# A change to a kernel

A Trainium2 kernel in raw Bass. Each change is traced through the code before it is run; then its result is given, and at the end why.

## The inputs

From the reference program:

~~~python
D_MODEL = 2048
BATCH = 1
SEQ = 512
DEPTH = 1
HEAD_DIM = 64
D_RWKV = 1024
D_FOX = D_MODEL - D_RWKV
H_RWKV = D_RWKV // HEAD_DIM
H_FOX = D_FOX // HEAD_DIM
D_DECAY_LORA = 64
D_AAA_LORA = 64
D_GATE_LORA = 160
D_FF = 4 * D_MODEL
D_PLE = 256
Q_BLOCK = 128
NORM_EPS = 1e-6
GN_EPS = 64e-5
N_SHIFT = 3 * D_RWKV + D_DECAY_LORA + D_AAA_LORA + D_GATE_LORA
D_IN = N_SHIFT + 3 * D_FOX + H_FOX
RWKV_SPLITS = [D_RWKV, 2 * D_RWKV, 3 * D_RWKV, 3 * D_RWKV + D_DECAY_LORA, 3 * D_RWKV + D_DECAY_LORA + D_AAA_LORA]
FOX_SPLITS = [D_FOX, 2 * D_FOX, 3 * D_FOX]
kernel_name = "hybrid_rwkv7_fox_parallel_heads"
_drawn_inputs = setup_inputs
def setup_inputs(seed: int = 0) -> dict:
    key = jax.random.key(seed)
    ks = jax.random.split(key, 32)
    f32 = jnp.float32
    def nrm(k, shape, scale):
        return jax.random.normal(k, shape, f32) * scale
    L = DEPTH
    return {
        "x": nrm(ks[0], (BATCH, SEQ, D_MODEL), 1.0),
        "p": nrm(ks[1], (DEPTH, BATCH, SEQ, D_PLE), 1.0),
        "norm_mix": 1.0 + nrm(ks[2], (L, D_MODEL), 0.02),
        "w_in": nrm(ks[3], (L, D_MODEL, D_IN), D_MODEL ** -0.5),
        "mu_shift": 0.5 + nrm(ks[4], (L, N_SHIFT), 0.1),
        "w0": nrm(ks[5], (L, D_RWKV), 0.5),
        "w2": nrm(ks[6], (L, D_DECAY_LORA, D_RWKV), D_DECAY_LORA ** -0.5),
        "a0": nrm(ks[7], (L, D_RWKV), 0.1),
        "a2": nrm(ks[8], (L, D_AAA_LORA, D_RWKV), D_AAA_LORA ** -0.5),
        "g2": nrm(ks[9], (L, D_GATE_LORA, D_RWKV), D_GATE_LORA ** -0.5),
        "k_k": 0.85 + nrm(ks[10], (L, D_RWKV), 0.02),
        "k_a": 1.0 + nrm(ks[11], (L, D_RWKV), 0.02),
        "r_k": nrm(ks[12], (L, H_RWKV, HEAD_DIM), 0.1),
        "gn_w": 1.0 + nrm(ks[13], (L, D_RWKV), 0.02),
        "gn_b": nrm(ks[14], (L, D_RWKV), 0.02),
        "b_f": 3.0 + nrm(ks[15], (L, H_FOX), 1.0),
        "q_norm": 1.0 + nrm(ks[16], (L, HEAD_DIM), 0.02),
        "k_norm": 1.0 + nrm(ks[17], (L, HEAD_DIM), 0.02),
        "w_out": nrm(ks[18], (L, D_MODEL, D_MODEL), D_MODEL ** -0.5),
        "norm_mlp": 1.0 + nrm(ks[19], (L, D_MODEL), 0.02),
        "w_ff1": nrm(ks[20], (L, D_MODEL, D_FF), D_MODEL ** -0.5),
        "w_ff2": nrm(ks[21], (L, D_FF, D_MODEL), D_FF ** -0.5),
        "norm_ple": 1.0 + nrm(ks[22], (L, D_MODEL), 0.02),
        "w_ple_gate": nrm(ks[23], (L, D_MODEL, D_MODEL), D_MODEL ** -0.5),
        "w_ple_proj": nrm(ks[24], (L, D_PLE, D_MODEL), D_PLE ** -0.5),
        "norm_final": 1.0 + nrm(ks[25], (D_MODEL,), 0.02),
    }
def setup_inputs(seed=0):
    import zlib
    import numpy as np
    out = dict(_drawn_inputs(seed))
    spreads = {}
    factors = {'norm_mix': 3.358,
     'a0': 2.994,
     'k_k': 200.0,
     'k_a': 5.58,
     'gn_w': 58.112,
     'gn_b': 62.768,
     'q_norm': 32.492,
     'k_norm': 37.654,
     'norm_mlp': 11.604,
     'norm_ple': 200.0,
     'norm_final': 20.369,
     'p': 8.0,
     'w_ple_gate': 8.0,
     'w_ple_proj': 8.0}
    for name, (base, spread) in spreads.items():
        noise = np.random.default_rng([zlib.crc32(name.encode()), seed]).standard_normal(out[name].shape)
        drawn = base * np.exp(spread * noise) if base else spread * noise
        out[name] = __import__('jax').numpy.asarray(drawn.astype(out[name].dtype))
    for name, factor in factors.items():
        out[name] = (out[name] * factor).astype(out[name].dtype)
    return out
~~~

## The kernel

This version passes the check below. Parts that the changes do not touch are left out, as marked.

~~~python
import numpy as np
from contextlib import ExitStack
import concourse.bass as bass
from concourse import mybir
F32 = mybir.dt.float32
F32R = mybir.dt.float32r
ALU = mybir.AluOpType
ACT = mybir.ActivationFunctionType
AX = mybir.AxisListType
P = 128
D = 2048
T = 512
KT = D // P
HD = 64
# ... lines 15 to 20 stand in the diff
N_SHIFT = 3 * DR + 64 + 64 + 160
EPS = 1e-6
GN_EPS = 64e-5
UK = KT // 2
NEG = -1e30
AGAIN = {"tile_scaled": ("narrow_hi_ready", 1), "sums_made": ("fox_split_too", 4), "mix_hi_ready": ("x_sums_taken", 1),
         "mix_split": ("narrow_split", 1), "part_landed0": ("x_landed0", 64), "part_landed1": ("x_landed1", 64), "part_landed2": ("r_landed", 128),
         "hidden_landed0": ("x_landed2", 64), "hidden_landed1": ("x_landed3", 64), "hidden_landed2": ("first_landed", 32),
         "hidden_landed3": ("once_landed", 160), "h2_landed0": ("kin_landed", 128), "h2_landed1": ("h_rest_landed", 16), "weight_sums_made": ("state_ready", 8),
         "products_taken": ("f_prepared", 1), "hidden_summed": ("odd_ready", 1), "hidden_relu": ("f_log", 1), "hidden_squared": ("f_exp", 1),
# ... lines 31 to 37 stand in the diff
Z_LEAD = 3
DECAY = float(np.exp(-0.5))
# ... lines 40 to 76 left out
def build(nc, x, p, norm_mix, w_in, mu_shift, w0, w2, a0, a2, g2, k_k, k_a, r_k, gn_w, gn_b, b_f, q_norm,
# ... lines 78 to 80 left out
    def sg(name):
        name = AGAIN[name][0] if name in AGAIN else name
        if name not in sems:
            sems[name] = ctx.enter_context(nc.semaphore(name))
        return sems[name]
    def past(name):
        return AGAIN[name][1]
    def sb(name, shape, where, dt=F32):
        n = 4
        for s in shape[1:]:
            n *= s
        t = nc.alloc_sbuf_tensor_at(name, shape, dt, offset=where[0])
        where[0] += (n + 63) // 64 * 64
        return t
    top = [(nc.sbuf_base + 63) // 64 * 64]
    base = top[0]
# ... lines 97 to 107 left out
    rstd = sb("rstd", [P, T], top)
    row_at = [top[0]]
    sumsq = sb("sumsq", [P, T], top)
    sq = sb("sq", [P, 2, T], top)
    ev = sb("ev", [P, 2, T], top)
# ... lines 113 to 122 left out
    acc_pair = nc.alloc_psum_tensor("acc", [P, 2, T], F32)
    acc = [acc_pair[:, i, :] for i in range(2)]
# ... lines 125 to 127 left out
    def dram(name, shape):
        return nc.dram_tensor(name, shape, F32, kind="Internal").ap()
    z_d = dram("z_d", (Z_TILES, P, T))
    zo_d = dram("zo_d", (48, T))
    h_d = dram("h_d", (KT, P, T))
    ab_d = dram("ab_d", (P, NC, 4, NPAIR, C))
    v_d = dram("v_d", (NC, P, NPAIR, C))
    bonus_d = dram("bonus_d", (NPAIR, P, T))
# ... lines 136 to 142 stand in the diff
            ("r_k", r_k, 8), ("gn_w", gn_w, 8), ("gn_b", gn_b, 8)]
# ... lines 144 to 282 left out
    HT = T // 2
    UNITS = 7
    PAIRS = FF // (2 * P)
    RING = 3 * PAIRS // 4
    STEPS = PAIRS + RING
    NJ = UK - 1
# ... lines 289 to 292 left out
    grown_part = sb("grown_part", [P, 2, T], [sums_at])
# ... lines 294 to 303 left out
    h2 = sb("h2", [P, KT, T], [base])
    stream = sb("hidden", [P, KT, 2, T], [base + 32 * 1024], F32R)
# ... lines 306 to 311 stand in the diff
    staged = [staged_all[:, n, :, :] for n in (0, 1, 4, 5)]
# ... lines 313 to 317 left out
    A11, A12, S1, S2, S3, S4, A22 = range(UNITS)
# ... lines 319 to 335 left out
    M_FF = M_OUT + KT
    M_FF2 = M_FF + STEPS * UNITS // 2
    M_GATE = M_FF2 + KT
# ... lines 339 to 345 stand in the diff
        if slot == NJ:
            return mix_last[:, u0:u0 + n, c]
        if i is None:
            return mix[:, u0:u0 + n, slot, c]
        return mix[:, u0:u0 + n, bass.ds(i + slot, 1), c].rearrange("p u a t -> p (u a) t")
    def ring_parts(u, c):
        return mix[:, u, :, c], mix_last[:, u, c]
    raw_turned = [0]
# ... lines 354 to 362 left out
    with nc.Block() as block:
        @block.sync
        def _(sp):
# ... lines 366 to 525 left out
            def load_second_parts(t, which):
                p, m = PAIRS + t, t % UK
                sums_made, turn = ((3, 1), (4, 5), (3, 5))[which]
# ... lines 529 to 542 left out
            def fill(n):
                u = FILL_TURN[n]
                sp.wait_ge(sg("unit_done"), FIRST + 2 + UNITS * (PAIRS - 1) + n + 1)
                if n >= 4:
                    sp.wait_ge(sg(f"refill_landed{n % 4}"), past(f"refill_landed{n % 4}") + 32)
                sp.dma_start(ring_parts(u, slice(HT, T))[0].bitcast(F32), hidden_block(u, slice(0, NJ))).then_inc(sg(f"refill_landed{n % 4}"), 16)
                sp.dma_start(mix_last[:, u:u + 1, HT:T].bitcast(F32), hidden_block(u, slice(NJ, UK))).then_inc(sg(f"refill_landed{n % 4}"), 16)
            def refill(t, b):
# ... lines 551 to 553 left out
                    sp.wait_ge(sg(f"refill_landed{b}"), past(f"refill_landed{b}") + FILLED[b])
# ... lines 555 to 569 stand in the diff
            fill(0)
            load_second_parts(0, 2)
            load_second_parts(0, 1)
# ... lines 573 to 585 stand in the diff
                        sp.wait_ge(sg("hidden_stored"), past("hidden_stored") + 16 * RING)
                        sp.wait_ge(sg("sums_stored"), past("sums_stored") + 16 * RING)
# ... lines 588 to 593 left out
                if t:
# ... lines 595 to 601 stand in the diff
                    refill(t, 3)
            def load_staged(q):
                if q < 4:
# ... lines 605 to 611 stand in the diff
            for q in range(4):
# ... lines 613 to 648 left out
        def _(pe):
# ... lines 650 to 813 left out
            def grown(dst, lhs, rhs, a, b, lv):
                for j in range(H):
                    for q in range(2):
                        for g in range(2):
                            i, o = heads[q ^ (g & a)], heads[q ^ (g & b)]
                            last = mm(low(dst[g])[o, j, :], lhs(i, g * H + j), rhs(i, g * H + j),
                                      start=lv == 1 and j == 0, stop=lv > 1 or j == H - 1, skip_group_check=lv > 1)
                return last
# ... lines 822 to 835 left out
            def turn(dst, src):
# ... lines 837 to 918 left out
            with nc.Fori(0, NC - 1, engines=bass.OrderedEngineSet([pe.engine]), hint_back_edge=True, head_slot={pe.engine: 0}) as c:
# ... lines 920 to 924 left out
                taken, turns = value(10 * c + 12), value(3 * c + 2)
# ... lines 926 to 939 left out
                turns = value(3 * c + 3)
# ... lines 941 to 1051 left out
            def seven_products(i, p):
                for u, (_, x, dst, fresh) in enumerate(pair_order(p)):
                    wh, wl = slots[slot_of[u]]
                    pe.wait_ge(sg("w_split"), i * UNITS + (FIRST + UNITS * p + max(turn_of(p, v) for v in range(u + 1)) + 3))
# ... lines 1056 to 1058 left out
                    elif u == 6:
                        pe.wait_ge(sg("hidden_summed"), i + (past("hidden_summed") + p))
                    else:
# ... lines 1062 to 1079 stand in the diff
            seven_products(0, 0)
# ... lines 1081 to 1141 left out
        def _(act):
# ... lines 1143 to 1162 left out
            def fold(hi, gain, f, n, b, gains=True):
                act.wait_ge(sg("h_ready"), n + 1)
                if gains:
                    A(hi[:, bass.ds(f, 1), :], h2[:, bass.ds(f, 1), :], ACT.Copy, scale=pc(gain, f)).then_inc(sg("operand_hi_ready"), 1)
                act.wait_ge(sg("squares_summed"), n + 1)
                settled()
                A(sq[:, b:b + 1, :], h2[:, bass.ds(f, 1), :], ACT.Square).then_inc(sg("squares_ready"), 1)
# ... lines 1170 to 1194 left out
            def stage(m, count, outer=0, body=None, between=None):
                with act.Fori(0, count // 2) as i:
                    for b in range(2):
                        next_units(i, m + b, outer, None if b else between)
                        if body:
                            body(i, b)
# ... lines 1201 to 1432 left out
                    what(n)
# ... lines 1434 to 1440 stand in the diff
                act.wait_ge(sg("squares_summed"), f + (KT + 1))
                settled()
                A(sq[:, b:b + 1, :], h[:, bass.ds(f, 1), :], ACT.Square).then_inc(sg("squares_ready"), 1)
            def mix_his(i, j0, which):
                def to(u0, n):
                    return mix_last[:, u0:u0 + n, 0:HT] if j0 == NJ else mix[:, u0:u0 + n, bass.ds(i + j0, 1), 0:HT].rearrange("p u a t -> p (u a) t")
                if which == "A1":
                    act.wait_ge(sg("tile_scaled"), i * 2 + (past("tile_scaled") + 2 * j0 + 2))
                    A(to(A11, 2), ev[:, :, 0:HT], ACT.Copy).then_inc(sg("mix_hi_ready"), 1)
# ... lines 1450 to 1478 left out
            def product_hi(i, p, u):
                weights = pair_order(p)[u][0]
                for n, w in enumerate((b11, b21, b22)):
                    if weights is w:
                        act.wait_ge(sg(f"part_landed{n}"), i * (16 if p < PAIRS else 32) + (past(f"part_landed{n}") + 16 * (p + 1 + max(p + 1 - PAIRS, 0))))
                for n, w in enumerate((bt1, bt2, bt3, bt4)):
                    if weights is w:
                        act.wait_ge(sg("weight_sums_made"), i * 4 + (past("weight_sums_made") + 4 * p + n + 1))
                if copied(p, u):
                    if p or u > 3:
                        act.wait_ge(sg("w_split"), i * UNITS + (FIRST + UNITS * p + (COPY_FREE if p > 1 else COPY_FREE_EARLY)[u] + 3))
                    A(copies[copy_of[u]].bitcast(F32R), weights, ACT.Copy)
                freed = FIRST + 2 + UNITS * p + (u - 2 if u < 3 else u - 6 if u == 3 else u - 3)
                if p == 0 and u < 4:
# ... lines 1493 to 1516 stand in the diff
            mix_his(0, NJ, "A12")
            product_hi(0, 0, 2)
# ... lines 1519 to 1525 left out
            for u in range(5):
                product_hi(0, 1, u)
            store_hidden(0, 0)
# ... lines 1529 to 1543 stand in the diff
                for hi, src in zip(ring_parts(u, slice(0, HT)), ring_parts(u, slice(HT, T))):
                    last = A(hi, src.bitcast(F32), ACT.Copy)
                last.then_inc(sg("refill_hi_ready"), 1)
            def refill_hi(i, t, b):
                u, n = BATCHES[b]
                act.wait_ge(sg(f"refill_landed{b}"), i * 16 + (past(f"refill_landed{b}") + FILLED[b] + 16 * (t + 1)))
                turn = None if t % UK == NJ else i
                A(ring(u, n, t % UK, slice(0, HT), turn), ring(u, n, t % UK, slice(HT, T), turn).bitcast(F32), ACT.Copy).then_inc(sg("refill_hi_ready"), 1)
            def second_his(i, t):
# ... lines 1553 to 1560 stand in the diff
                refill_hi(i, t - 1, 3)
                for u in range(5, UNITS):
# ... lines 1563 to 1572 left out
            product_hi(0, PAIRS, 2)
# ... lines 1574 to 1580 stand in the diff
            refill_hi(0, 0, 0)
            for g in range(RING // UK):
# ... lines 1583 to 1587 left out
            def first_hidden(q):
                act.wait_ge(sg(f"hidden_landed{q % 4}"), past(f"hidden_landed{q % 4}") + 16 * (q // 4 + 1))
                act.wait_ge(sg("unit_done"), FIRST + 2 + UNITS * (STEPS - 1) + free_after[q] + 1)
# ... lines 1591 to 1594 left out
            hi_unit(0, 0, M_FF2, early=1)
            first_hidden(4)
# ... lines 1597 to 1603 stand in the diff
                act.wait_ge(sg("p_transposed"), 1)
# ... lines 1605 to 1608 left out
            def gated(i, b):
                act.wait_ge(sg("gate_scaled"), 2 * i + (b + 1))
                A(gt[:, b, :], ev[:, b, :], ACT.Sigmoid).then_inc(sg("gate_ready"), 1)
# ... lines 1612 to 1642 left out
        def _(dve):
# ... lines 1644 to 1671 left out
            def fold(hi, lo, gain, f, n):
                dve.wait_ge(sg("operand_hi_ready"), n + 1)
                V.scalar_tensor_tensor(lo[:, bass.ds(f, 1), :], h2[:, bass.ds(f, 1), :], pc(gain, f), hi[:, bass.ds(f, 1), :].bitcast(F32),
                                       ALU.mult, ALU.subtract).then_inc(sg("operand_split"), 1)
# ... lines 1676 to 1684 left out
            def stage(m, count, outer=0, body=None, early=None, between=None):
                with dve.Fori(0, count // 2) as i:
                    for b in range(2):
                        if b:
                            next_units(i, m + b, outer)
                        else:
                            next_units(i, m, outer, early, between)
                        dve.wait_ge(sg("unit_done"), i * 4 + outer * 2 + (2 + Z_ODD + 2 * (m + b + 1)))
                        body(i, b)
            def take_x(f, b):
                dve.wait_ge(sg("x_transposed"), f + 5)
                V.tensor_copy(h[:, bass.ds(f, 1), :], bank[1 + b][:, :].rearrange("p (a t) -> p a t", a=1)).then_inc(sg("h_ready"), 1)
# ... lines 1697 to 1708 left out
                    V.tensor_tensor(nw_lo[:, :, :], nw[:, :, :], nw_hi[:, :, :].bitcast(F32), ALU.subtract).then_inc(sg("narrow_split"), 1)
# ... lines 1710 to 1720 left out
                V.tensor_tensor(ev[:, b, :], acc[b][:, :], rstd[:, :], ALU.mult).then_inc(sg("acc_taken"), 1)
# ... lines 1722 to 1730 left out
                            V.tensor_tensor(ev[:, b, :], acc[b][:, :], rstd[:, :], ALU.mult).then_inc(sg("acc_taken"), 1)
# ... lines 1732 to 1748 left out
                    V.tensor_scalar(f3[:, :], f1[:, :], -1.0, None, ALU.mult).then_inc(sg("c_ready"), 1)
# ... lines 1750 to 1994 left out
                    dve.sem_inc(sg("operand_split"), UK)
                dve.wait_ge(sg("operand_hi_ready"), KT + UK + k + 1)
                V.tensor_tensor(a_lo[k], y_all[:, k, :], a_hi[k].bitcast(F32), ALU.subtract).then_inc(sg("operand_split"), 1)
# ... lines 1998 to 2020 left out
            def grow_tile(i, j, b):
                dve.wait_ge(sg("unit_done"), i * 2 + (OUT_U + 2 * j + b + 3))
                grow(i + j, b)
                dve.wait_ge(sg("acc_taken"), i * 2 + (M_OUT + 2 * j + b + 3))
                dve.sem_inc(sg("h_ready"), 1)
            def mix_los(i, j0, which):
                def half(u0, n, c):
                    if which == "A11":
                        return row_hi[:, c].rearrange("p (a t) -> p a t", a=1)
                    return mix_last[:, u0:u0 + n, c] if j0 == NJ else mix[:, u0:u0 + n, bass.ds(i + j0, 1), c].rearrange("p u a t -> p (u a) t")
# ... lines 2031 to 2036 stand in the diff
            lo_unit(1, OUT_U + 1)
            def out_pair(i, j0, last=()):
# ... lines 2039 to 2047 left out
            def product_lo(i, p, u):
                weights = pair_order(p)[u][0]
                hi, lo = slots[slot_of[u]]
                dve.wait_ge(sg("w_hi_ready"), i * UNITS + (FIRST + UNITS * p + turn_of(p, u) + 1))
                V.tensor_tensor(lo, weights, copies[copy_of[u]] if copied(p, u) else hi.bitcast(F32), ALU.subtract).then_inc(sg("w_split"), 1)
# ... lines 2053 to 2058 left out
            def take_first(i, p):
                await_product(i, p, 0)
                if p == 0:
                    dve.wait_ge(sg("sums_made"), past("sums_made") + 4 * NJ + 3)
                    dve.wait_ge(sg("mix_split"), past("mix_split") + 4 * NJ + 3)
                V.reduce_sum(first_sum, halves_of(bank[0]), AX.X).then_inc(sg("products_taken"), 1)
            def sum_11(i, p):
# ... lines 2066 to 2072 stand in the diff
                V.tensor_tensor(ev[:, 0, 0:HT], bank[1][:, HT:T], ev[:, 0, 0:HT], ALU.add).then_inc(sg("products_taken"), 1)
            def take_16(i, p, n, u):
# ... lines 2075 to 2089 left out
            def sum_21(i, p):
                await_product(i, p, 6)
                then(V.tensor_tensor(ev[:, 0, HT:T], bank[3][:, 0:HT], sum_167, ALU.add))
                V.tensor_tensor(ev[:, 0, HT:T], bank[3][:, HT:T], ev[:, 0, HT:T], ALU.add).then_inc(sg("hidden_summed"), 1)
            def begin_pair(i, p):
# ... lines 2095 to 2097 left out
                product_lo(i, p, 5)
# ... lines 2099 to 2111 stand in the diff
            take_first(0, 0)
            product_lo(0, 0, 3)
# ... lines 2114 to 2117 left out
            dve.wait_ge(sg("mix_split"), past("mix_split") + 4 * NJ + 4)
# ... lines 2119 to 2146 left out
            def fill_lo(n):
                u = FILL_TURN[n]
# ... lines 2149 to 2160 stand in the diff
                take_167(i, p - 1, 4)
                sum_22(i, p - 1)
# ... lines 2163 to 2182 stand in the diff
            fill_lo(0)
            product_lo(0, PAIRS, 0)
            sum_12(0, PAIRS - 1)
# ... lines 2186 to 2203 stand in the diff
                with dve.Fori(0, UK - 2) as i:
# ... lines 2205 to 2208 left out
            def first_lo(q):
                dve.wait_ge(sg("operand_hi_ready"), 2 * KT + 2 * q + 2)
                V.tensor_tensor(stream[:, 2 * q:2 * q + 2, 1, :], staged[q % 4], stream[:, 2 * q:2 * q + 2, 0, :].bitcast(F32),
                                ALU.subtract).then_inc(sg("operand_split"), 2)
            raw_turned[0] = 1
            dve.wait_ge(sg("w_split"), FIRST + 2 + UNITS * STEPS)
            dve.sem_inc(sg("acc_taken"), M_FF2 - M_FF)
# ... lines 2216 to 2223 left out
            lo_unit(1, Z_ODD + 2 * M_FF2 + 1)
            first_lo(4)
# ... lines 2226 to 2243 stand in the diff
                invert_root(2)
            def ple_unit(n, b):
                dve.wait_ge(sg("ple_hi_ready"), n + 1)
                V.tensor_tensor(pw_lo[:, b, :, :], pw[:, b, :, :], pw_hi[:, b, :, :].bitcast(F32), ALU.subtract).then_inc(sg("ple_split"), 1)
            def gated(i, b):
                n = 2 * i + b
                dve.wait_ge(sg("unit_done"), i * 4 + (2 + Z_ODD + 2 * (M_GATE + b + 1)))
                V.tensor_tensor(ev[:, b, :], acc[b][:, :], rstd[:, :], ALU.mult).then_inc(sg("acc_taken"), 1)
                dve.wait_ge(sg("acc_taken"), 2 * i + (M_GATE + b + 3))
# ... lines 2253 to 2257 left out
                V.tensor_tensor(h2[:, bass.ds(n, 1), :], h2[:, bass.ds(n, 1), :], gt[:, b:b + 1, :], ALU.add).then_inc(sg("h_ready"), 1)
# ... lines 2259 to 2284 left out
        def _(pool):
            G = nc.gpsimd
            pool.sem_inc(sg("squares_summed"), 2 + KT)
            G.memset(prow[:, :, :], 0.0).then_inc(sg("cleared"), 1)
            def sums(n):
# ... lines 2290 to 2292 left out
                def add(i, b):
# ... lines 2294 to 2337 left out
                load_tile(i, n, v_in[:, :], "fv_landed")
                store_tile(i, n + 1)
                load_tile(i, n + 1, rin[:, 1:], "rin_landed")
# ... lines 2341 to 2350 left out
            load_tile(i, n, v_in[:, :], "fv_landed")
            store_tile(i, n + 1)
            load_tile(i, n + 1, rin[:, 1:], "rin_landed")
# ... lines 2354 to 2386 left out
            pool.wait_ge(sg("n_ready"), 5 * NC)
            pool.wait_ge(sg("sumsq_spread"), 1)
            G.memset(sumsq[:, :], 0.0).then_inc(sg("cleared"), 1)
            pool.wait_ge(sg("cleared"), 9)
            def add_square(i, b):
                pool.wait_ge(sg("squares_ready"), 2 * i + (KT + b + 1))
                G.tensor_tensor(sumsq[:, :], sumsq[:, :], sq[:, b, :], ALU.add).then_inc(sg("squares_summed"), 1)
                pool.wait_ge(sg("squares_summed"), 2 * i + (KT + b + 3))
            def sum_tiles(i, j=0):
# ... lines 2396 to 2401 stand in the diff
                G.tensor_tensor(s2, s1, a11, ALU.subtract).then_inc(sg("sums_made"), 1)
                pool.wait_ge(sg("sums_made"), i * 4 + (past("sums_made") + 4 * j + 3))
                G.tensor_tensor(s4, a12, s2, ALU.subtract).then_inc(sg("sums_made"), 1)
            def sum_weights(i, p, which):
# ... lines 2406 to 2438 left out
            def sum_hidden(i, k):
                a11, a21, a12, a22 = sq[:, 0, 0:HT], sq[:, 0, HT:T], sq[:, 1, 0:HT], sq[:, 1, HT:T]
                s1, s2, s3, s4 = (hidden_sums[:, n, :] for n in range(4))
                made = past("hidden_sums_made") + 4 * k
                pool.wait_ge(sg("hidden_squared"), i + (past("hidden_squared") + k + 1))
                if k or not isinstance(i, int):
                    pool.wait_ge(sg("sums_stored"), i * 16 + (past("sums_stored") + 16 * k))
                G.tensor_tensor(s1, a21, a22, ALU.add).then_inc(sg("hidden_sums_made"), 1)
                G.tensor_tensor(s3, a11, a21, ALU.subtract).then_inc(sg("hidden_sums_made"), 1)
                pool.wait_ge(sg("hidden_sums_made"), i * 4 + (made + 1))
# ... lines 2449 to 2504 stand in the diff
_INS = ["x", "p", "norm_mix", "w_in", "mu_shift", "w0", "w2", "a0", "a2", "g2", "k_k", "k_a", "r_k", "gn_w", "gn_b",
        "b_f", "q_norm", "k_norm", "w_out", "norm_mlp", "w_ff1", "w_ff2", "norm_ple", "w_ple_gate", "w_ple_proj",
# ... lines 2507 to 2520 left out
~~~

## The check

Each version is built for the chip and then run in the instruction-level simulator with its race detector on. The run must end, and the outputs must be finite and agree with the reference within bounds. A version can fail by a data race, a semaphore race, a deadlock, NaN or inf, wrong values, a read of memory that it has not written, or a refusal by the build. The simulator fills memory that was never written with NaN and refuses most reads of bytes that still belong to an earlier tile.

## Change 1, to the kernel above

~~~diff
--- before.py
+++ after.py
@@ -15,6 +15,7 @@
 DR = 1024
 NPAIR = DR // P
 FF = 4 * D
+RING_SLOTS = 3 * FF // (8 * P)
 DPLE = 256
 C = 64
 NC = T // C
@@ -31,7 +32,8 @@
          "hidden_stored": ("narrow_landed", 32), "h_stored_again": ("chunk_landed", 256),
          "sums_stored": ("c_stored", 16), "hidden_sums_made": ("fox_split_too", 36), "refill_landed0": ("early_landed", 144), "refill_landed1": ("output_landed", 224),
          "refill_landed2": ("side_landed", 512), "refill_landed3": ("parameters_landed", 304), "refill_hi_ready": ("x_sums_taken", 34),
-         "refilled": ("narrow_split", 34), "grown": ("n_ready", 40), "rows_moved": ("chunk_landed", 384)}
+         "filled": ("narrow_split", 34), "refilled": ("n_ready", 40), "rows_moved": ("chunk_landed", 384),
+         "rows_grown": ("c_ready", 1), "grown_landed0": ("fv_landed", 128), "grown_landed1": ("rin_landed", 128)}
 Z_TILES = 50
 Z_PAIR = 6
 Z_COLUMNS = (DR, N_SHIFT, N_SHIFT + DR, N_SHIFT + 2 * DR, 0, 2 * DR)
@@ -136,7 +138,9 @@
     fox_d = dram("fox_d", (NPAIR, P, T))
     c_d = dram("c_d", (2 * NPAIR, T))
     hid_d = dram("hid_d", (FF // (2 * P), P, 2, T))
-    hid_sums_d = dram("hid_sums_d", (FF // (2 * P), P, 4, T // 2))
+    hid_sums_d = dram("hid_sums_d", (RING_SLOTS, P, 4, T // 2))
+    grown_d = dram("grown_d", (KT, P, T))
+    grown_v = grown_d.rearrange("k p t -> p k t")
     h_v = h_d.rearrange("k p t -> p k t")
     rows = [("norm_mix", norm_mix, 16), ("norm_mlp", norm_mlp, 16), ("norm_ple", norm_ple, 16),
             ("norm_final", norm_final, 16), ("w0", w0, 8), ("a0", a0, 8), ("k_k", k_k, 8), ("k_a", k_a, 8),
@@ -306,6 +310,7 @@
     g_hi_all = sb("g_hi_all", [P, KT, T], [base + 96 * 1024], F32R)
     g_lo_all = sb("g_lo_all", [P, KT, T], [base + 128 * 1024], F32R)
     hidden_sums = sb("hidden_sums", [P, 4, HT], [base + 162 * 1024])
+    rows_y = sb("rows_y", [P, KT, T], [base + 128 * 1024])
     row_pair_of = (sumsq, tmp)
     g_hi, g_lo = ([t[:, k, :] for k in range(KT)] for t in (g_hi_all, g_lo_all))
     staged_all = sb("staged", [P, 6, 2, T], [base + 130 * 1024])
@@ -339,7 +344,7 @@
     FIRST = Z_ODD + 2 * M_FF
     SKIPPED = STEPS * UNITS // 2
     FILL_TURN = (A11, A12, S2, S1, S3, S4, A22)
-    FILLS_OF_POOL = (2, 3)
+    FILLS_OF_POOL = (3, 5)
     BATCHES = ((A11, 2), (S1, 2), (S3, 2), (A22, 1))
     FILLED = (64, 64, 64, 32)
     def ring(u0, n, slot, c, i=None):
@@ -555,15 +560,17 @@
                 sp.wait_ge(sg("unit_done"), FIRST + 2 + UNITS * (PAIRS + t) + (2, 4, 6, 7)[b])
                 src = (hid_d[k, :, :, 0:HT], hid_sums_d[k, :, 0:2, :], hid_sums_d[k, :, 2:4, :], hid_d[k, :, 1:2, HT:T])[b]
                 sp.dma_start(ring(u, n, t % UK, slice(HT, T)).bitcast(F32), src).then_inc(sg(f"refill_landed{b}"), 16)
+            def moved(t):
+                return past("rows_moved") + 32 * t + 32 * max(t - UK, 0)
             def load_rows(t):
-                sp.wait_ge(sg("rows_moved"), past("rows_moved") + 64 * t)
+                sp.wait_ge(sg("rows_moved"), moved(t))
                 for b in range(2):
-                    sp.dma_start(row_pair_of[b][:, :], h_d[2 * (t % UK) + b]).then_inc(sg("rows_moved"), 16)
+                    sp.dma_start(row_pair_of[b][:, :], grown_d[2 * (t % UK) + b]).then_inc(sg("rows_moved"), 16)
             def store_rows(t):
-                sp.wait_ge(sg("grown"), past("grown") + len(FILLS_OF_POOL) + 3 * (t + 1))
-                sp.wait_ge(sg("rows_moved"), past("rows_moved") + 64 * t + 32)
+                sp.wait_ge(sg("rows_grown"), past("rows_grown") + 2 * (t + 1))
+                sp.wait_ge(sg("rows_moved"), moved(t) + (32 if t >= UK else 0))
                 for b in range(2):
-                    sp.dma_start(h_d[2 * (t % UK) + b], row_pair_of[b][:, :]).then_inc(sg("rows_moved"), 16)
+                    sp.dma_start(grown_d[2 * (t % UK) + b], row_pair_of[b][:, :]).then_inc(sg("rows_moved"), 16)
             sp.wait_ge(sg("hidden_stored"), past("hidden_stored") + 16 * UK)
             sp.wait_ge(sg("sums_stored"), past("sums_stored") + 16 * UK)
             load_second_parts(0, 0)
@@ -573,13 +580,12 @@
             fill(1)
             fill(2)
             fill(3)
+            fill(4)
             load_second_parts(1, 0)
-            fill(4)
             fill(5)
+            fill(6)
             load_second_parts(1, 2)
             load_second_parts(1, 1)
-            fill(6)
-            load_rows(0)
             for t in range(RING):
                 if t < RING - 1:
                     if t == 0:
@@ -595,7 +601,7 @@
                     store_rows(t - 1)
                 if t < RING - 1:
                     refill(t, 1)
-                if t:
+                if t >= UK:
                     load_rows(t)
                 if t < RING - 1:
                     refill(t, 2)
@@ -605,7 +611,7 @@
                     sp.wait_ge(sg("weight_sums_made"), past("weight_sums_made") + 4 * STEPS)
                     sp.wait_ge(sg("w_split"), FIRST + UNITS * (STEPS - 1) + 3 + 3)
                     sp.wait_ge(sg("hidden_stored"), past("hidden_stored") + 16 * PAIRS)
-                    sp.wait_ge(sg("sums_stored"), past("sums_stored") + 16 * (PAIRS - 1))
+                    sp.wait_ge(sg("sums_stored"), past("sums_stored") + 16 * RING)
                 else:
                     sp.wait_ge(sg("operand_split"), 2 * KT + 2 * (q - 3))
                 sp.dma_start(staged[q % 4], hid_d[RING + q]).then_inc(sg(f"hidden_landed{q % 4}"), 16)
@@ -1062,18 +1068,18 @@
                         pe.wait_ge(sg("products_taken"), i * 6 + (past("products_taken") + 6 * (p - 1) + (5, 2, 7, 6, 9, 10)[u]))
                     if p == PAIRS:
                         if u in FILLS_OF_POOL:
-                            pe.wait_ge(sg("grown"), past("grown") + FILLS_OF_POOL.index(u) + 1)
+                            pe.wait_ge(sg("refilled"), past("refilled") + FILLS_OF_POOL.index(u) + 1)
                         else:
-                            pe.wait_ge(sg("refilled"), past("refilled") + (1, 2, 0, 0, 3, 4, 5)[u])
+                            pe.wait_ge(sg("filled"), past("filled") + (1, 2, 3, 0, 4, 0, 5)[u])
                     elif p > PAIRS and u % 2 == 0:
-                        pe.wait_ge(sg("refilled"), i * 4 + (past("refilled") + UNITS - len(FILLS_OF_POOL) + 4 * (p - PAIRS - 1) + u // 2 + 1))
+                        pe.wait_ge(sg("refilled"), i * 4 + (past("refilled") + len(FILLS_OF_POOL) + 4 * (p - PAIRS - 1) + u // 2 + 1))
                     if p == 1 and u == 1:
                         pe.wait_ge(sg("mean_square_ready"), 2)
                     for j in range(UK):
                         if p == 0 and u == 0 and j == 0:
                             pe.wait_ge(sg("mix_split"), past("mix_split") + 4 * (NJ - 1) + 1)
                         if p == 0 and j == NJ:
-                            pe.wait_ge(sg("mix_split"), past("mix_split") + 4 * NJ + (1, 2, 3, 4, 4, 4, 5)[u])
+                            pe.wait_ge(sg("mix_split"), past("mix_split") + 4 * NJ + (-1, 2, 3, 4, 4, 4, 5)[u])
                         mm(dst[:, :], wh[:, j, :], mixed(x, j, p < PAIRS), start=fresh and j == 0, stop=False, skip_group_check=True)
                         last = mm(dst[:, 0:HT], wl[:, j, :], mixed(x, j, p < PAIRS)[:, 0:HT], start=False, stop=j == NJ, skip_group_check=True)
                     last.then_inc(sg("unit_done"), 1)
@@ -1434,7 +1440,13 @@
             def scale_tile(i, f0, b):
                 f = i * 2 + (f0 + b) if not isinstance(i, int) else f0 + b
                 act.wait_ge(sg("h_ready"), f + (KT + 1))
-                act.wait_ge(sg("mix_split"), i * 4 + (past("mix_split") + 4 * (f0 // 2)))
+                if f0 < 2 * NJ:
+                    act.wait_ge(sg("mix_split"), i * 4 + (past("mix_split") + 4 * (f0 // 2)))
+                elif b:
+                    act.wait_ge(sg("mix_split"), past("mix_split") + 4 * NJ)
+                else:
+                    act.wait_ge(sg("mix_split"), past("mix_split") + 4 * (NJ - 1) + 1)
+                    act.wait_ge(sg("sums_made"), past("sums_made") + 4 * NJ)
                 A(ev[:, b:b + 1, :], h[:, bass.ds(f, 1), :], ACT.Copy, scale=pc("norm_mlp", f)).then_inc(sg("tile_scaled"), 1)
             def square_tile(i, f0, b):
                 f = i * 2 + (f0 + b) if not isinstance(i, int) else f0 + b
@@ -1493,24 +1505,25 @@
                     freed = FIRST + min(u + 1, 2)
                 act.wait_ge(sg("unit_done"), i * UNITS + freed)
                 A(slots[slot_of[u]][0], weights, ACT.Copy).then_inc(sg("w_hi_ready"), 1)
-            def store_hidden(i, p):
+            def store_hidden(i, p, sums=True):
                 act.wait_ge(sg("hidden_summed"), i + (past("hidden_summed") + p + 1))
                 if p:
                     act.wait_ge(sg("hidden_stored"), i * 16 + (past("hidden_stored") + 16 * p))
-                    act.wait_ge(sg("hidden_sums_made"), i * 4 + (past("hidden_sums_made") + 4 * p))
+                    if sums:
+                        act.wait_ge(sg("hidden_sums_made"), i * 4 + (past("hidden_sums_made") + 4 * p))
                 A(sq[:, :, :], ev[:, :, :], ACT.Relu).then_inc(sg("hidden_relu"), 1)
                 act.wait_ge(sg("hidden_relu"), i + (past("hidden_relu") + p + 1))
                 A(sq[:, :, :], sq[:, :, :], ACT.Square).then_inc(sg("hidden_squared"), 1)
                 act.wait_ge(sg("hidden_squared"), i + (past("hidden_squared") + p + 1))
                 act.dma_start(hid_d[bass.ds(i + p, 1), :, :, :].rearrange("a p b t -> (a p) b t"), sq[:, :, :]).then_inc(sg("hidden_stored"), 16)
-                if p:
+                if p and sums:
                     act.dma_start(hid_sums_d[bass.ds(i + (p - 1), 1), :, :, :].rearrange("a p b t -> (a p) b t"), hidden_sums[:, :, :]).then_inc(
                         sg("sums_stored"), 16)
             product_hi(0, 0, 0)
-            mix_his(0, NJ - 1, "S")
-            mix_his(0, NJ - 1, "A22")
             scale_tile(0, 2 * NJ, 0)
             mix_his(0, NJ, "A11")
+            mix_his(0, NJ - 1, "A22")
+            mix_his(0, NJ - 1, "S")
             square_tile(0, 2 * NJ, 0)
             product_hi(0, 0, 1)
             scale_tile(0, 2 * NJ, 1)
@@ -1529,15 +1542,16 @@
             for u in range(5, UNITS):
                 product_hi(0, 1, u)
             root(1)
-            with act.Fori(0, PAIRS - 2) as i:
-                product_hi(i, 2, 3)
-                product_hi(i, 2, 0)
-                product_hi(i, 2, 1)
-                product_hi(i, 2, 2)
-                product_hi(i, 2, 4)
-                store_hidden(i, 1)
-                for u in range(5, UNITS):
-                    product_hi(i, 2, u)
+            for p, turns in ((2, RING), (RING + 2, PAIRS - RING - 2)):
+                with act.Fori(0, turns) as i:
+                    product_hi(i, p, 3)
+                    product_hi(i, p, 0)
+                    product_hi(i, p, 1)
+                    product_hi(i, p, 2)
+                    product_hi(i, p, 4)
+                    store_hidden(i, p - 1, p == 2)
+                    for u in range(5, UNITS):
+                        product_hi(i, p, u)
             def fill_hi(n):
                 u = FILL_TURN[n]
                 act.wait_ge(sg(f"refill_landed{n % 4}"), past(f"refill_landed{n % 4}") + (32 if n < 4 else 64))
@@ -1553,8 +1567,8 @@
                 p = PAIRS + t
                 product_hi(i, p, 3)
                 product_hi(i, p, 0)
+                refill_hi(i, t - 1, 1)
                 product_hi(i, p, 1)
-                refill_hi(i, t - 1, 1)
                 product_hi(i, p, 2)
                 refill_hi(i, t - 1, 2)
                 product_hi(i, p, 4)
@@ -1574,7 +1588,7 @@
             fill_hi(4)
             product_hi(0, PAIRS, 4)
             fill_hi(5)
-            store_hidden(0, PAIRS - 1)
+            store_hidden(0, PAIRS - 1, False)
             product_hi(0, PAIRS, 5)
             fill_hi(6)
             product_hi(0, PAIRS, 6)
@@ -1597,7 +1611,7 @@
             hi_unit(1, 0, M_FF2, early=1)
             for q in range(5, UK):
                 first_hidden(q)
-            act.wait_ge(sg("grown"), past("grown") + len(FILLS_OF_POOL) + 3 * RING)
+            raw_turned[0] = 1
             stage(M_GATE - KT, KT, body=lambda i, b: fold(g_hi_all, "norm_ple", 2 * i + b, 2 * i + (b + 2 * KT), b))
             def prepare():
                 root(2)
@@ -2031,6 +2045,10 @@
                 u0, n, src = {"A1": (A11, 2, ev[:, :, 0:HT]), "A11": (A11, 1, ev[:, 0:1, 0:HT]), "A12": (A12, 1, ev[:, 1:2, 0:HT]),
                               "S1": (S1, 1, tile_sums[:, 0:1, :]), "S": (S2, 3, tile_sums[:, 1:4, :]), "A22": (A22, 1, ev[:, 1:2, HT:T])}[which]
                 turn = (("A11", "A12", "S1", "S", "A22") if j0 == NJ else ("A1", "S1", "S", "A22")).index(which)
+                if j0 == NJ - 1 and turn > 1:
+                    turn = 6 - turn
+                if j0 == NJ and which == "A11":
+                    turn = -2
                 dve.wait_ge(sg("mix_hi_ready"), i * 4 + (past("mix_hi_ready") + 4 * j0 + turn + 1))
                 V.tensor_tensor(half(u0, n, slice(HT, T)), src, half(u0, n, slice(0, HT)).bitcast(F32), ALU.subtract).then_inc(sg("mix_split"), 1)
             dve.wait_ge(sg("half_taken"), KT)
@@ -2066,7 +2084,7 @@
                 await_product(i, p, 1)
                 taken(i, p, 1)
                 if p > PAIRS:
-                    dve.wait_ge(sg("grown"), i * 3 + (past("grown") + len(FILLS_OF_POOL) + 3 * (p - PAIRS) - 2))
+                    dve.wait_ge(sg("rows_grown"), i * 2 + (past("rows_grown") + 2 * (p - PAIRS)))
                 elif p:
                     dve.wait_ge(sg("hidden_relu"), i + (past("hidden_relu") + p))
                 then(V.tensor_tensor(ev[:, 0, 0:HT], bank[1][:, 0:HT], first_sum, ALU.add))
@@ -2099,13 +2117,13 @@
                 take_16(i, p, 3, 2)
                 product_lo(i, p, 6)
                 take_fifth(i, p, 3)
+            grow_tile(0, NJ, 0)
             product_lo(0, 0, 0)
-            mix_los(0, NJ - 1, "S")
+            mix_los(0, NJ, "A11")
             mix_los(0, NJ - 1, "A22")
-            grow_tile(0, NJ, 0)
-            mix_los(0, NJ, "A11")
             grow_tile(0, NJ, 1)
             product_lo(0, 0, 1)
+            mix_los(0, NJ - 1, "S")
             mix_los(0, NJ, "A12")
             product_lo(0, 0, 2)
             mix_los(0, NJ, "S1")
@@ -2149,12 +2167,18 @@
                 dve.wait_ge(sg("refill_hi_ready"), past("refill_hi_ready") + n + 1)
                 for hi, lo in zip(ring_parts(u, slice(0, HT)), ring_parts(u, slice(HT, T))):
                     last = V.tensor_tensor(lo, lo.bitcast(F32), hi.bitcast(F32), ALU.subtract)
-                last.then_inc(sg("refilled"), 1)
-            def refill_lo(i, t, b):
-                u, n = BATCHES[b]
-                dve.wait_ge(sg("refill_hi_ready"), i * 4 + (past("refill_hi_ready") + UNITS + 4 * t + b + 1))
-                hi, lo = (ring(u, n, t % UK, c, None if t % UK == NJ else i) for c in (slice(0, HT), slice(HT, T)))
-                V.tensor_tensor(lo, lo.bitcast(F32), hi.bitcast(F32), ALU.subtract).then_inc(sg("refilled"), 1)
+                last.then_inc(sg("filled"), 1)
+            def grow_rows(i, t):
+                dve.wait_ge(sg("hidden_summed"), i + (past("hidden_summed") + PAIRS + t + 1))
+                if t < UK:
+                    dve.wait_ge(sg("rows_moved"), i * 32 + (past("rows_moved") + 32 * t))
+                else:
+                    dve.wait_ge(sg("rows_moved"), i * 64 + (past("rows_moved") + 64 * t - 32 * UK + 32))
+                for b in range(2):
+                    if t < UK:
+                        V.tensor_copy(row_pair_of[b][:, :], ev[:, b, :]).then_inc(sg("rows_grown"), 1)
+                    else:
+                        V.tensor_tensor(row_pair_of[b][:, :], row_pair_of[b][:, :], ev[:, b, :], ALU.add).then_inc(sg("rows_grown"), 1)
             def second_pair(i, t):
                 p = PAIRS + t
                 product_lo(i, p, 3)
@@ -2163,20 +2187,16 @@
                 product_lo(i, p, 0)
                 sum_12(i, p - 1)
                 product_lo(i, p, 1)
-                refill_lo(i, t - 1, 1)
                 sum_21(i, p - 1)
                 product_lo(i, p, 2)
-                refill_lo(i, t - 1, 2)
+                grow_rows(i, t - 1)
                 take_first(i, p)
                 product_lo(i, p, 4)
-                refill_lo(i, t - 1, 3)
                 sum_11(i, p)
                 product_lo(i, p, 5)
                 take_16(i, p, 3, 2)
                 product_lo(i, p, 6)
                 take_fifth(i, p, 3)
-                if t < RING - 1:
-                    refill_lo(i, t, 0)
             product_lo(0, PAIRS, 3)
             take_167(0, PAIRS - 1, 4)
             sum_22(0, PAIRS - 1)
@@ -2186,18 +2206,17 @@
             fill_lo(1)
             product_lo(0, PAIRS, 1)
             sum_21(0, PAIRS - 1)
+            fill_lo(2)
             product_lo(0, PAIRS, 2)
             take_first(0, PAIRS)
+            product_lo(0, PAIRS, 4)
             fill_lo(4)
-            product_lo(0, PAIRS, 4)
             sum_11(0, PAIRS)
-            fill_lo(5)
             product_lo(0, PAIRS, 5)
             take_16(0, PAIRS, 3, 2)
             fill_lo(6)
             product_lo(0, PAIRS, 6)
             take_fifth(0, PAIRS, 3)
-            refill_lo(0, 0, 0)
             for g in range(RING // UK):
                 if g:
                     second_pair(0, g * UK)
@@ -2226,18 +2245,22 @@
             sum_21(0, STEPS - 1)
             for q in range(5, UK):
                 first_lo(q)
-            def grow_second(i, b, n):
-                V.tensor_tensor(grown_part[:, b, :], acc[b][:, :], rstd[:, :], ALU.mult).then_inc(sg("acc_taken"), 1)
-                dve.wait_ge(sg("acc_taken"), 2 * i + (n + b + 3))
-                return V.tensor_tensor(h2[:, bass.ds(2 * i + b, 1), :], h2[:, bass.ds(2 * i + b, 1), :], grown_part[:, b:b + 1, :], ALU.add)
-            def grown(f0):
+            grow_rows(0, RING - 1)
+            def grown(f0, n):
                 def body(i, b):
-                    grow_second(i + f0 // 2, b, M_FF2).then_inc(sg("h_ready"), 1)
-                    fold(g_hi_all, g_lo_all, "norm_ple", 2 * i + (f0 + b), 2 * i + (f0 + b + 3 * KT))
+                    f = 2 * i + (f0 + b)
+                    for rows in ("h2", "grown"):
+                        dve.wait_ge(sg(f"{rows}_landed{n}"), past(f"{rows}_landed{n}") + 16)
+                    part = grown_part[:, b:b + 1, :]
+                    V.tensor_tensor(part, rows_y[:, bass.ds(f, 1), :], acc[b][:, :].rearrange("p (a t) -> p a t", a=1), ALU.add).then_inc(sg("acc_taken"), 1)
+                    dve.wait_ge(sg("acc_taken"), 2 * i + (M_FF2 + f0 + b + 3))
+                    V.tensor_tensor(part, part, rstd[:, None, :], ALU.mult).then_inc(sg("rows_grown"), 1)
+                    dve.wait_ge(sg("rows_grown"), 2 * i + (past("rows_grown") + 2 * RING + f0 + b + 1))
+                    V.tensor_tensor(h2[:, bass.ds(f, 1), :], h2[:, bass.ds(f, 1), :], part, ALU.add).then_inc(sg("h_ready"), 1)
+                    fold(g_hi_all, g_lo_all, "norm_ple", f, 2 * i + (f0 + b + 3 * KT))
                 return body
-            for n in range(2):
-                dve.wait_ge(sg(f"h2_landed{n}"), past(f"h2_landed{n}") + 16)
-                stage(M_FF2 + n * UK, UK, body=grown(n * UK))
+            for n, f0, count in ((0, 0, 4), (1, 4, KT - 4)):
+                stage(M_FF2 + f0, count, body=grown(f0, n))
             def split_p():
                 dve.wait_ge(sg("p_hi_ready"), 1)
                 V.tensor_tensor(p_lo[:, :, :], p_t[:, :, :], p_hi[:, :, :].bitcast(F32), ALU.subtract).then_inc(sg("p_split"), 1)
@@ -2396,6 +2419,8 @@
                 a11, a21, a12, a22 = ev[:, 0, 0:HT], ev[:, 0, HT:T], ev[:, 1, 0:HT], ev[:, 1, HT:T]
                 s1, s2, s3, s4 = (tile_sums[:, n, :] for n in range(4))
                 pool.wait_ge(sg("tile_scaled"), i * 2 + (past("tile_scaled") + 2 * j + 2))
+                if j == NJ:
+                    pool.wait_ge(sg("mix_split"), past("mix_split") + 4 * NJ + 1)
                 G.tensor_tensor(s1, a21, a22, ALU.add).then_inc(sg("sums_made"), 1)
                 G.tensor_tensor(s3, a11, a21, ALU.subtract).then_inc(sg("sums_made"), 1)
                 pool.wait_ge(sg("sums_made"), i * 4 + (past("sums_made") + 4 * j + 1))
@@ -2449,56 +2474,56 @@
                 G.tensor_tensor(s2, s1, a11, ALU.subtract).then_inc(sg("hidden_sums_made"), 1)
                 pool.wait_ge(sg("hidden_sums_made"), i * 4 + (made + 3))
                 G.tensor_tensor(s4, a12, s2, ALU.subtract).then_inc(sg("hidden_sums_made"), 1)
-            def pair_sums(i, p):
-                sum_weights(i, p, 1)
-                sum_hidden(i, p - 2)
+            with pool.Fori(0, RING) as i:
+                sum_weights(i, 2, 1)
+                sum_hidden(i, 0)
                 for which in (2, 3, 4):
-                    sum_weights(i, p, which)
-            with pool.Fori(0, PAIRS - 2) as i:
-                pair_sums(i, 2)
-            def scale_rows(i, t):
-                made = past("grown") + len(FILLS_OF_POOL) + 3 * t
-                pool.wait_ge(sg("hidden_summed"), i + (past("hidden_summed") + PAIRS + t + 1))
-                if t == 0:
-                    pool.wait_ge(sg("hidden_stored"), past("hidden_stored") + 16 * PAIRS)
-                else:
-                    pool.wait_ge(sg("grown"), i * 3 + made)
-                G.tensor_tensor(sq[:, :, :], ev[:, :, :], rstd[:, None, :].broadcast_to([P, 2, T]), ALU.mult).then_inc(sg("grown"), 1)
-            def add_rows(i, t):
-                made = past("grown") + len(FILLS_OF_POOL) + 3 * t
-                pool.wait_ge(sg("grown"), i * 3 + (made + 1))
-                pool.wait_ge(sg("rows_moved"), i * 64 + (past("rows_moved") + 64 * t + 32))
-                for b in range(2):
-                    G.tensor_tensor(row_pair_of[b][:, :], row_pair_of[b][:, :], sq[:, b, :], ALU.add).then_inc(sg("grown"), 1)
+                    sum_weights(i, 2, which)
+            with pool.Fori(0, PAIRS - RING - 1) as i:
+                for which in (1, 2, 3, 4):
+                    sum_weights(i, RING + 2, which)
             def fill_lo(n):
                 u = FILL_TURN[n]
                 pool.wait_ge(sg("refill_hi_ready"), past("refill_hi_ready") + n + 1)
                 for hi, lo in zip(ring_parts(u, slice(0, HT)), ring_parts(u, slice(HT, T))):
                     last = G.tensor_tensor(lo, lo.bitcast(F32), hi.bitcast(F32), ALU.subtract)
-                last.then_inc(sg("grown"), 1)
-            pair_sums(0, PAIRS)
-            for n in FILLS_OF_POOL:
-                fill_lo(n)
-            for which in (1, 2, 3, 4):
-                sum_weights(0, PAIRS + 1, which)
+                last.then_inc(sg("refilled"), 1)
+            def refill_lo(i, t, b):
+                u, n = BATCHES[b]
+                pool.wait_ge(sg("refill_hi_ready"), i * 4 + (past("refill_hi_ready") + UNITS + 4 * t + b + 1))
+                hi, lo = (ring(u, n, t % UK, c, None if t % UK == NJ else i) for c in (slice(0, HT), slice(HT, T)))
+                G.tensor_tensor(lo, lo.bitcast(F32), hi.bitcast(F32), ALU.subtract).then_inc(sg("refilled"), 1)
             def second_sums(i, t):
-                scale_rows(i, t - 2)
+                if t > 1:
+                    refill_lo(i, t - 2, 2)
+                    refill_lo(i, t - 2, 3)
+                else:
+                    fill_lo(3)
                 sum_weights(i, PAIRS + t, 1)
-                add_rows(i, t - 2)
-                for which in (2, 3, 4):
-                    sum_weights(i, PAIRS + t, which)
-            second_sums(0, 2)
-            with pool.Fori(0, RING - 3) as i:
-                second_sums(i, 3)
-            scale_rows(0, RING - 2)
-            add_rows(0, RING - 2)
+                if t == 1:
+                    fill_lo(5)
+                refill_lo(i, t - 1, 0)
+                sum_weights(i, PAIRS + t, 2)
+                sum_weights(i, PAIRS + t, 3)
+                refill_lo(i, t - 1, 1)
+                sum_weights(i, PAIRS + t, 4)
+            for g in range(RING // UK):
+                if g:
+                    second_sums(0, g * UK)
+                second_sums(0, g * UK + 1)
+                with pool.Fori(0, UK - 2) as i:
+                    second_sums(i, g * UK + 2)
+            refill_lo(0, RING - 2, 2)
+            refill_lo(0, RING - 2, 3)
             pool.wait_ge(sg("unit_done"), FIRST + 2 + UNITS * STEPS)
-            pool.dma_start(h2[:, 0:UK, :], h_v[:, 0:UK, :]).then_inc(sg("h2_landed0"), 16)
-            scale_rows(0, RING - 1)
-            add_rows(0, RING - 1)
+            pool.wait_ge(sg("w_landed1"), 16 * (M_FF2 + 1 - SKIPPED + 3))
+            pool.dma_start(h2[:, 0:4, :], h_v[:, 0:4, :]).then_inc(sg("h2_landed0"), 16)
+            pool.wait_ge(sg("operand_split"), 3 * KT)
+            pool.dma_start(rows_y[:, 0:4, :], grown_v[:, 0:4, :]).then_inc(sg("grown_landed0"), 16)
             pool.wait_ge(sg("unit_done"), FIRST + 2 + UNITS * STEPS + 4)
-            pool.wait_ge(sg("rows_moved"), past("rows_moved") + 64 * RING)
-            pool.dma_start(h2[:, UK:KT, :], h_v[:, UK:KT, :]).then_inc(sg("h2_landed1"), 16)
+            pool.wait_ge(sg("rows_moved"), past("rows_moved") + 32 * UK + 64 * (RING - UK))
+            pool.dma_start(rows_y[:, 4:KT, :], grown_v[:, 4:KT, :]).then_inc(sg("grown_landed1"), 16)
+            pool.dma_start(h2[:, 4:KT, :], h_v[:, 4:KT, :]).then_inc(sg("h2_landed1"), 16)
             for n in (2, 3):
                 sums(n)
     ctx.close()
~~~

### Trace

1. Hunks in order.
- RING_SLOTS = 3*8192/1024 = 24. AGAIN gains `filled`, `refilled` (now on n_ready), `rows_grown` and `grown_landed0/1`.
- `hid_sums_d` shrinks to 24 slots; `grown_d` is a new DRAM tensor.
- `rows_y` takes SBUF base+128K to 160K.
- FILLS_OF_POOL becomes (3, 5).
- SP: `moved`, load and store of rows through `grown_d`, a new fill order, and the staged wait on `sums_stored`.
- PE: waits on `refilled`, `filled` and `mix_split`.
- Act: `scale_tile`, `store_hidden(sums)`, the order of mix_his, split loops, `refill_hi` moved, the `grown` wait removed.
- DVE: mix turns, `rows_grown`, `grow_rows`, `refill_lo` removed, the final `grown` stage.
- Pool: `sum_tiles` wait, split loops, `refill_lo`, the final DMAs.

2. Semaphore bases. NPAIR = 8, so fv_landed and rin_landed at 16 a tile end at 128, and NC = 8, so n_ready ends at `5 * NC` = 40. `filled` keeps the old base of `refilled`, narrow_split 34. The increment of c_ready is printed once, which fits base 1. These agree.

3. Tile mix, last two tiles (NJ = 7). Act order after S1 of tile 6 (count 26): A11 of tile 7 is 27, A22 of tile 6 is 28, S is 29, A12 is 30. DVE turns: S has `6 - 2` = 4, so 24+4+1 = 29; A22 has 3, so 28; A11 has -2, so 28-2+1 = 27. All match, and the DVE code has that order, so `mix_split` carries the same numbers.

4. Is ev[0] overwritten early by `scale_tile(0, 2*NJ, 0)`? Its readers for tile 6 are A1 (lo at mix_split 25) and the pool's sums. It waits for `4 * (NJ - 1) + 1` = 25 and sums_made 28. The b = 1 call waits for 28, when A22 has been read. Pool overwrites tile_sums only past mix_split 29, which is S. PE's first unit at j = 7 waits for 28-1 = 27, which is A11; its next waits for 30, which covers S of tile 6. This closes on counts.

5. Could that order lock? Pool `sum_tiles` for j = 7 needs mix_split 29. DVE reaches S after `product_lo(0, 0, 1)`, which needs Act `product_hi(0, 0, 1)`; Act comes to that after S hi, and S hi needs only the sums of tile 6. No cycle appears.

6. Hidden sums. PAIRS = 32, RING = 24. Act's first loop has p = 2..25 and stores pairs 1..24 and sums 0..23. The second has 6 turns, pairs 25..30, and the tail stores pair 31. Pool runs `sum_hidden` 24 times. The store at p = 24 (i = 23) waits hidden_sums_made 96, so sq of pair 23 has been read. After that nobody sums sq, and `hidden_stored` still guards it. SP's `sums_stored + 16 * RING` is the total, 384. Refill's k line is left out; a window that goes round 24 pairs fits the old wait on RING.

7. Weight sums. Pool's second loop has 7 turns from p = 26, so its last is p = 32 = PAIRS. Act's counts for parts are `16*(p+1+max(p+1-PAIRS,0))`: 16*34 at 32, with stride 32 from there. If `sum_weights` used the same expression, 6*16+16*27 = 16*33 would be one DMA short at the last turn. The old code made p = PAIRS a call of its own. The body of `sum_weights` is left out, so whether it waits on part_landed in this form cannot be read. The question stays open as the main risk.

8. Fills. DVE makes units 0, 1, 2, 4, 6, and PE waits (1,2,3,·,4,·,5). Pool makes 3 then 5, and PE waits refilled 1 and 2. Then refill t gives 2+4t+b+1, and PE's formula for p = 33, u = 0 gives 3. Pool's order is (0,0),(0,1),(0,2),(0,3),(1,0), so the numbers follow. In the loops t-2 has slots 0..5 and t-1 slots 1..6; slot 7 comes in the unrolled calls, and the tail does (22,2),(22,3).

9. Does fill_lo(5) lock behind `sum_weights(i, PAIRS + t, 1)`? That needs parts of t = 1, loaded by SP after `fill(4)`, on splits of p = 32. Product 5 needs unit 1 done (freed u-3), product 6 unit 2, which DVE's `fill_lo(2)` serves. PE unit 5 is not among these. It closes. In later turns refill(t-2, 2..3) precedes sum 1 of t, and Act has b = 1 before product 1, so PE units 4 and 6 can proceed. SP's exact position of part loads is left out.

10. Rows. moved(t) = 32t + 32*max(t-8,0). For t = 8 the load waits 256 and grow_rows waits 512-256+32 = 288. At t = 23 the load waits 736+480 = 1216, the add 1248, and after the store 1280 = `32*UK + 64*(RING-UK)`. Loops never straddle t = 8, because grow_rows(0, 7) comes from the unrolled second_pair(0, 8). Rows 0..15 of grown_d are written by t < 8 before any load. ev is protected: sum_11 at p waits rows_grown 2*(p-32), both increments of the row before.

11. Final store. `grow_rows(0, RING - 1)` stands after `first_lo` 5..7, so SP must load staged 5..7 before its last store_rows. That order lies in left-out lines and cannot be settled.

12. rows_y overlaps staged (130K to 154K) and g_lo. The first DMA waits operand_split 3*KT = 48 = 32 + 8*2, which is the last first_lo. It reads rows of t = 16 and 17, whose stores DVE waited for in grow_rows(18) and later, before that split. The rest waits for 1280. g_lo[f] is written after rows_y[f] was read, since the fold waits on operand_hi_ready, which follows h_ready.

13. Removed waits. The old pool guard on hidden_stored before sq is gone; SP waits `16 * PAIRS` before staged loads, and Act needs hidden_landed before its folds. Sumsq and tmp are free for pool `sums` after the wait for 1280.

14. The new add takes one PSUM input (acc) and one SBUF input, which is legal on VectorE: the Trainium skill's PSUM page allows one PSUM tensor. (y + acc)*rstd equals the old sum of scaled parts. acc_taken 2i+M_FF2+f0+b+3 and rows_grown 48 plus the index follow the increments.

15. Weighing: every printed count closes. The riskiest new access is pool's read of the weights of p = 32 in a stride-16 loop, then SP's last store order. The riskiest printed one is rows_y over staged, closed by `operand_split, 3 * KT`. If it fails, a race on the parts is the likeliest, but no printed line shows it. The forecast is a narrow pass.

Verdict before the run: it passes the check (chance of passing: 60 in 100).

### Result

The version failed with a semaphore race.

~~~text
SemaphoreRace: Pool (I-11711) waits for semaphore $102 x_landed0 >= 592, which can be met by SP (I-663) (incremented it to 592) and also by SP (I-664) (incremented it to 608): on hardware the wait may pass after either.
~~~

## Trying a fix

Step 7 found this fault. `part_landed0` is `x_landed0` from 64, so the seventh turn's 16*33 gives Pool's 592, while p = PAIRS needs 16*34, or 608, SP's second increment. Pool needs its own call for p = PAIRS; Act's printed loops already stop at 31.

~~~diff
--- before.py
+++ after.py
@@ -2480,7 +2480,9 @@
                 for which in (2, 3, 4):
                     sum_weights(i, 2, which)
-            with pool.Fori(0, PAIRS - RING - 1) as i:
+            with pool.Fori(0, PAIRS - RING - 2) as i:
                 for which in (1, 2, 3, 4):
                     sum_weights(i, RING + 2, which)
+            for which in (1, 2, 3, 4):
+                sum_weights(0, PAIRS, which)
             def fill_lo(n):
                 u = FILL_TURN[n]
~~~

The loop now covers p = 26 to 31, and `sum_weights(0, PAIRS, which)` likely waits for 64 + 16*34 = 608, as in the earlier version, where it was also a separate call. The number and order of the sums stay the same, so no later count moves. What remains is a second fault hidden by the first, above all in the last `store_rows`, Pool's new `w_landed1` wait or `rows_y` over `staged`. Chance of passing: 77 in 100.

The patched version passed the check.

The pass confirms that ending the loop at pair 31 and giving pair 32 its own call, with its own count, cures the fault; the patched version was not run on a chip. The patch keeps the change whole and all the sums in their order. The cause and forecast rest partly on the left-out body of `sum_weights`. The pass found nothing wrong with `rows_y` over `staged` or the last `store_rows`, but tested neither hunk alone.

## Why change 1 failed

A counted loop adds one fixed step per turn, while the count printed in `product_hi` steps by 16 up to pair 31 and by 32 from there. Before the change, `pair_sums(0, PAIRS)` after a loop of `PAIRS - 2` kept the two apart. The Trainium skill's DMA page says that a wait can pass on early increments of a second DMA sharing the semaphore; Pool could sum weights that have not landed, so a chip would likely be harmed.

The trace in hindsight. Step 7 had the fault: "6*16+16*27 = 16*33 would be one DMA short at the last turn", and it noted that the old code made pair 32 a call of its own. It then left the question open because the body of `sum_weights` is left out.

The printed code gave more. `i * (16 if p < PAIRS else 32)` in `product_hi` is chosen from the starting p, so no loop that starts below PAIRS can include PAIRS with the right count. Every printed Act call for pair 32 is outside such a loop, for example `product_hi(0, PAIRS, 2)`. The parts are the same DMAs whoever waits.

Step 15 claims too much in "every printed count closes": step 7 had left a count open, and it called for a lower chance of passing than 60 in 100. Its "no printed line shows it" is true only of the wait inside `sum_weights`, since the printed loop bound and the count in `product_hi` already pointed to the fault. The forecast of a pass was wrong, while its fallback, "a race on the parts is the likeliest", named the right place. The totals 1280 and 1248 in step 10 hold, and the patched version passed with them unchanged.

To carry over. When a change moves an iteration that stood alone into a counted loop, compute each wait at the loop's last trip and compare it with the producer's count there, above all where the producer begins to issue two DMAs per trip instead of one.
